# A change to a kernel

A Trainium2 kernel in Tile. Each change is traced through the code before it is run; then its result is given, and at the end why.

## The inputs

From the reference program:

~~~python
D_MODEL = 1024
BATCH = 1
SEQ = 512
DEPTH = 2
N_A = DEPTH // 2
N_B = DEPTH - N_A
PLE_DIM = 256
N_HEADS = 16
HEAD_DIM = 64
ROPE_DIM = 32
QK_DIM = HEAD_DIM + ROPE_DIM
Q_LORA = 384
KV_LORA = 256
MIX_WIDTH = N_HEADS * HEAD_DIM
MLA_IN = Q_LORA + KV_LORA + ROPE_DIM + MIX_WIDTH
SB_IN = 2 * MIX_WIDTH
ROPE_THETA = 10000.0
Q_BLOCK = 128
EPS = 1e-6
kernel_name = "yoco_mla_stickbreaking_hybrid"
_drawn_inputs = setup_inputs
def setup_inputs(seed: int = 0) -> dict:
    key = jax.random.key(seed)
    ks = jax.random.split(key, 24)
    def w(k, shape, fan_in):
        return jax.random.normal(k, shape, jnp.float32) * (fan_in ** -0.5)
    def gain(k, shape):
        return 1.0 + 0.02 * jax.random.normal(k, shape, jnp.float32)
    x = jax.random.normal(ks[0], (BATCH, SEQ, D_MODEL), jnp.float32)
    p = jax.random.normal(ks[1], (DEPTH, BATCH, SEQ, PLE_DIM), jnp.float32)
    offs = jax.random.randint(ks[2], (BATCH, 1), 0, 1024, dtype=jnp.int32)
    positions = offs + jnp.arange(SEQ, dtype=jnp.int32)[None, :]
    return {
        "x": x,
        "p": p,
        "positions": positions,
        "mla_ln_g": gain(ks[3], (N_A, D_MODEL)),
        "mla_w_in": w(ks[4], (N_A, D_MODEL, MLA_IN), D_MODEL),
        "mla_q_norm_g": gain(ks[5], (N_A, Q_LORA)),
        "mla_kv_norm_g": gain(ks[6], (N_A, KV_LORA)),
        "mla_w_q_up": w(ks[7], (N_A, Q_LORA, N_HEADS * QK_DIM), Q_LORA),
        "mla_w_kv_up": w(ks[8], (N_A, KV_LORA, N_HEADS * 2 * HEAD_DIM), KV_LORA),
        "mla_q_head_g": gain(ks[9], (N_A, QK_DIM)),
        "mla_k_head_g": gain(ks[10], (N_A, QK_DIM)),
        "mla_w_out": w(ks[11], (N_A, MIX_WIDTH, D_MODEL), MIX_WIDTH),
        "kv_ln_g": gain(ks[12], (D_MODEL,)),
        "w_kv_shared": w(ks[13], (D_MODEL, 2 * MIX_WIDTH), D_MODEL),
        "sb_ln_g": gain(ks[14], (N_B, D_MODEL)),
        "sb_w_in": w(ks[15], (N_B, D_MODEL, SB_IN), D_MODEL),
        "sb_w_out": w(ks[16], (N_B, MIX_WIDTH, D_MODEL), MIX_WIDTH),
        "ple_w_proj": w(ks[17], (DEPTH, PLE_DIM, D_MODEL), PLE_DIM),
        "ple_w_gate": w(ks[18], (DEPTH, D_MODEL, D_MODEL), D_MODEL),
    }
def setup_inputs(seed=0):
    import zlib
    import numpy as np
    out = dict(_drawn_inputs(seed))
    spreads = {}
    factors = {'mla_ln_g': 8.0,
     'mla_q_norm_g': 8.0,
     'mla_kv_norm_g': 8.0,
     'mla_q_head_g': 8.0,
     'mla_k_head_g': 8.0,
     'kv_ln_g': 8.0,
     'sb_ln_g': 8.0}
    for name, (base, spread) in spreads.items():
        noise = np.random.default_rng([zlib.crc32(name.encode()), seed]).standard_normal(out[name].shape)
        drawn = base * np.exp(spread * noise) if base else spread * noise
        out[name] = __import__('jax').numpy.asarray(drawn.astype(out[name].dtype))
    for name, factor in factors.items():
        out[name] = (out[name] * factor).astype(out[name].dtype)
    return out
~~~

## The kernel

This version passes the check below. Parts that the changes do not touch are left out, as marked.

~~~python
from contextlib import contextmanager
import concourse.bass as bass
from concourse import mybir
from concourse.masks import make_identity
F32 = mybir.dt.float32
F32R = mybir.dt.float32r
BF16 = mybir.dt.bfloat16
I32 = mybir.dt.int32
AF = mybir.ActivationFunctionType
ALU = mybir.AluOpType
AX = mybir.AxisListType
PSUM = bass.MemoryType.PSUM
DRAM = bass.MemoryType.DRAM
P = 128
S = 512
D = 1024
NK = D // P
NT = S // P
NH = 16
HD = 64
RD = 32
QK = HD + RD
QL = 384
KL = 256
GH = 4
NG = NH // GH
EPS = 1e-6
NEG = -1.0e30
NCOL = 29
C_LN, C_QN, C_KVN, C_KVLN, C_SBLN = 0, 8, 11, 13, 21
INV_FREQ = [1.0, 0.5623413324356079, 0.3162277638912201, 0.17782793939113617, 0.10000000149011612,
            0.05623412877321243, 0.03162277862429619, 0.017782794311642647, 0.009999999776482582,
            0.005623413249850273, 0.003162277862429619, 0.0017782794311642647, 0.0010000000474974513,
            0.000562341301701963, 0.0003162277862429619, 0.00017782794020604342]
PTC = 11 * P
WARM = 10
MLA_LEAD = (4, 4, 2)
SB_LEAD = 1
MLA_PRIO = (50, 50, 50, 50)
SB_PRIO = (0, 100, 0, 100)
MLA_FILL = (0, 100)
SB_FILL = (0, 300)
GATES = (4, 1, 1, 2, 0)
HALVES = (0, 0, 2, 6)
EMBEDS = (0, 8, 9)
SPREAD = "gst"
SPREAD_PLE = "gstt"
def _two_pi_parts():
    import math
    rest = 2.0 * math.pi
    parts = []
    for _ in range(2):
        e = math.floor(math.log2(abs(rest)))
        q = 2.0 ** (e - 11)
        c = round(rest / q) * q
        parts.append(c)
        rest -= c
    parts.append(rest)
    return parts
def f32(ap):
    return ap.bitcast(F32)
def trunk_kernel(tc, A):
    from contextlib import ExitStack
    with ExitStack() as ctx:
        Trunk(ctx, tc, A).run()
class Trunk:
    def __init__(self, ctx, tc, A):
        self.tc, self.nc, self.A = tc, tc.nc, A
        self.cp = ctx.enter_context(tc.tile_pool(name="cp", bufs=1))
        self.sp = ctx.enter_context(tc.tile_pool(name="sp", bufs=1))
        self.pp = ctx.enter_context(tc.tile_pool(name="pp", bufs=1, space=PSUM))
        self.dp = ctx.enter_context(tc.tile_pool(name="dp", bufs=1, space=DRAM))
        self.n = 0
    BUFS = {"A": 8, "B": 10, "qk": 8, "hat": 6, "gate": 8, "v": 2, "f": 6, "e": 12, "ws": 3, "wh": 2, "wl": 2, "R": 1,
            "sm": 16, "smg": 3, "g": 2, "s": 2, "t": 3, "o": 1}
    def t(self, shape, dt, tag):
        self.n += 1
        return self.sp.tile(shape, dt, tag=tag, name=f"{tag}{self.n}", bufs=self.BUFS[tag])
    def ps(self, shape, tag):
        self.n += 1
        return self.pp.tile(shape, F32, tag=tag, name=f"{tag}{self.n}", bufs=self.BUFS[tag])
    @contextmanager
    def pri(self, d):
        self.tc.cur_priority += d
        yield
        self.tc.cur_priority -= d
    def gps(self, shape):
        tag = self.cyc[0]
        self.cyc = self.cyc[1:] + tag
        return self.ps(shape, tag)
    def const(self, shape, dt, name):
        return self.cp.tile(shape, dt, tag=name, name=name)
    def mm3(self, ps, wh, wl, xh, xl, first, last):
        mm = self.nc.tensor.matmul
        mm(ps, lhsT=wh, rhs=xh, start=first, stop=False)
        mm(ps, lhsT=wh, rhs=xl, start=False, stop=False)
        mm(ps, lhsT=wl, rhs=xh, start=False, stop=last)
    def split_w(self, src, shape, lo_engine=None):
        nc = self.nc
        lo_engine = lo_engine or self.lo_engine
        wh = self.t(shape, F32R, "wh")
        wl = self.t(shape, F32R, "wl")
        nc.scalar.copy(out=wh, in_=src)
        lo_engine.tensor_tensor(out=wl, in0=src, in1=f32(wh), op=ALU.subtract)
        return wh, wl
    def load_w(self, src, shape):
        ws = self.t(shape, F32, "ws")
        self.nc.sync.dma_start(out=ws, in_=src)
        return ws
    def split_act(self, src, tag, scale=None, lo_engine=None):
        nc = self.nc
        if tag == "A":
            pair = self.t([P, 2, S], F32R, tag)
            hi, lo = pair[:, 0], pair[:, 1]
        else:
            hi, lo = [self.t([P, S], F32R, x) for x in ((tag, tag) if isinstance(tag, str) else tag)]
        if scale is None:
            nc.scalar.copy(out=hi, in_=src)
            (lo_engine or nc.vector).tensor_tensor(out=lo, in0=src, in1=f32(hi), op=ALU.subtract)
        else:
            nc.scalar.activation(hi, src, AF.Copy, scale=scale)
            nc.vector.scalar_tensor_tensor(out=lo, in0=src, scalar=scale, in1=f32(hi), op0=ALU.mult, op1=ALU.subtract)
        return hi, lo
    def gemm(self, w_dram, acts, evac, first=None):
        for m in range(w_dram.shape[0]):
            self.gemm_chunk(w_dram[m], m, acts, evac, k0=first(m) if first else 0)
    def gemm_chunk(self, *args, **kw):
        for _ in self.gemm_gen(*args, **kw):
            pass
    def gemm_gen(self, w_dram, m, acts, evac, gain=None, k0=0, k1=NK, parts=1):
        nc = self.nc
        nk = k1 - k0
        with self.pri(-self.wp):
            ws = self.load_w(w_dram[:, k0:k1], [P, nk, P])
            lo_engine = None
            if gain is not None:
                nc.gpsimd.tensor_tensor(out=ws, in0=ws, in1=gain.unsqueeze(2).to_broadcast((P, nk, P)), op=ALU.mult)
                lo_engine = self.sb_lo
            wh, wl = self.split_w(ws, [P, nk, P], lo_engine)
        w = S // parts
        for i in range(parts):
            cs = slice(i * w, (i + 1) * w)
            ps = self.gps([P, w])
            for k in range(nk):
                xh, xl = acts[k0 + k]
                with self.pri(self.mp):
                    self.mm3(ps, wh[:, k], wl[:, k], xh[:, cs], xl[:, cs], k == 0, k == nk - 1)
                if k == NK // 2 - 1 and k < nk - 1:
                    yield
            with self.pri(-self.wp):
                evac(m, ps, cs) if parts > 1 else evac(m, ps)
    def row_of(self, col):
        nc = self.nc
        ps = self.ps([P, S], "o")
        for t in range(NT):
            nc.tensor.transpose(ps[:, t * P:(t + 1) * P], col[:, t:t + 1].to_broadcast((P, P)), self.ident)
        r = self.t([P, S], F32, "R")
        nc.scalar.copy(out=r, in_=ps)
        return r
    def setup(self):
        nc, A = self.nc, self.A
        self.maskb = self.const([P, S], BF16, "maskb")
        nc.vector.memset(self.maskb, 0.0)
        idle = self.maskb[:, 0:S - P]
        wps = self.ps([P, S - P], "t")
        nc.scalar.activation(self.const([P, 1], F32, "tbl"), idle[:, 0:1], AF.Square)
        for _ in range(WARM):
            nc.tensor.matmul(wps, lhsT=idle[:, 0:P], rhs=idle, start=True, stop=True)
        self.ident = self.const([P, P], F32, "ident")
        make_identity(nc, self.ident)
        self.ones = self.const([P, P], F32, "ones")
        nc.vector.memset(self.ones, 1.0)
        self.mhalf = self.const([P, 1], F32, "mhalf")
        nc.vector.memset(self.mhalf, -0.5)
        self.mask = self.const([P, S], BF16, "mask")
        nc.gpsimd.memset(self.mask, 0.0)
        nc.gpsimd.affine_select(out=self.mask[:, S - P:S], in_=self.mask[:, S - P:S], pattern=[[-1, P]],
                                compare_op=ALU.is_ge, fill=NEG, base=0, channel_multiplier=1)
        nc.gpsimd.affine_select(out=self.maskb[:, S - P:S], in_=self.maskb[:, S - P:S], pattern=[[-1, P]],
                                compare_op=ALU.not_equal, fill=1.0, base=0, channel_multiplier=1)
        self.maskp = self.const([P, 3 * P], BF16, "maskp")
        nc.vector.memset(self.maskp, 0.0)
        for c in (1, 2):
            d = self.maskp[:, c * P:(c + 1) * P]
            nc.gpsimd.affine_select(out=d, in_=d, pattern=[[-1, P]], compare_op=ALU.not_equal, fill=1.0, base=0,
                                    channel_multiplier=1)
        self.pt = []
# ... lines 188 to 194 left out
    def load_small(self):
        nc, A = self.nc, self.A
        self.hg = self.const([QK, 2], F32, "hg")
        nc.sync.dma_start(out=self.hg, in_=A["head_cols"])
        self.grow = self.const([P, 2 * RD], F32, "grow")
        nc.sync.dma_start(out=self.grow, in_=A["rope_gains"].to_broadcast((P, 2 * RD)))
        self.pos = self.const([P, NT], I32, "pos")
        nc.sync.dma_start(out=self.pos, in_=A["positions"])
    def rope_tables(self):
        nc = self.nc
        v = nc.vector
        H = RD // 2
# ... lines 207 to 244 left out
    def rope(self, out, x, ct, st):
        nc = self.nc
        H = RD // 2
        t1 = self.t(list(x.shape), F32, "f")
        if len(x.shape) == 4:
            ct, st = [a.unsqueeze(2).to_broadcast(x.shape) for a in (ct, st)]
        lo, hi = [(slice(None),) * (len(x.shape) - 1) + (q,) for q in (slice(0, H), slice(H, RD))]
        nc.gpsimd.tensor_tensor(out=t1[lo], in0=x[hi], in1=st[lo], op=ALU.mult)
        nc.gpsimd.tensor_tensor(out=t1[hi], in0=x[lo], in1=st[hi], op=ALU.mult)
        nc.gpsimd.tensor_tensor(out=out, in0=x, in1=ct, op=ALU.mult)
        nc.gpsimd.tensor_tensor(out=out, in0=out, in1=t1, op=ALU.add)
    def mla_in(self):
        nc, A = self.nc, self.A
        gc = self.const([P, NCOL], F32, "gc")
        self.gc = gc
        MC = (QL + KL) // P
# ... lines 261 to 265 left out
        def square(k):
            if k == 0:
                nc.scalar.activation(sqx, xss[k], AF.Square)
            else:
                sq = self.t([P, S], F32, "f")
                nc.scalar.activation(sq, xss[k], AF.Square)
                nc.gpsimd.tensor_tensor(out=sqx, in0=sqx, in1=sq, op=ALU.add)
# ... lines 273 to 343 left out
    def k_rope(self):
        nc, v = self.nc, self.nc.vector
        t0, krc = self.krw
        ws = self.load_w(self.A["w_r"], [P, NK, RD])
# ... lines 348 to 371 left out
        self.rope(self.krot, kr, *self.tabs[1])
    def gate_raw(self, R, tag):
        def evac(m, ps):
            g = self.t([P, S], F32, tag)
            self.nc.vector.tensor_tensor(out=g, in0=ps, in1=R, op=ALU.mult)
            self.gates[m] = g
        return evac
    def silu(self, m):
        nc = self.nc
        sg = self.t([P, S], F32, "f")
        nc.scalar.activation(sg, self.gates[m], AF.Sigmoid)
        nc.gpsimd.tensor_tensor(out=self.gates[m], in0=self.gates[m], in1=sg, op=ALU.mult)
    def gated(self, m):
        o = self.outs[m]
        e = self.nc.gpsimd if m < NK - 1 else self.nc.vector
        e.tensor_tensor(out=o, in0=o, in1=self.gates[m], op=ALU.mult)
        self.og[m] = self.split_act(o, "A")
    def mla_group(self, g, res):
        nc, A, v = self.nc, self.A, self.nc.vector
# ... lines 391 to 422 left out
        V = self.t([P, NT, GH, 2 * HD], F32R, "v")
# ... lines 424 to 442 left out
        v.tensor_tensor(out=r4(fb), in0=r4(rk), in1=b4(self.sx), op=ALU.mult)
        eng = v if g < NG - 1 else nc.gpsimd
        for i, k in enumerate(kn):
            hs = slice(2 * i, 2 * i + 2)
            eng.tensor_tensor(out=k[:, :, :, 0:HD], in0=k[:, :, :, 0:HD],
                            in1=r4(fa)[:, :, hs].unsqueeze(3).to_broadcast((P, NT, 2, HD)), op=ALU.mult)
            eng.tensor_tensor(out=k[:, :, :, HD:QK], in0=self.krot.unsqueeze(2).to_broadcast((P, NT, 2, RD)),
                            in1=r4(fb)[:, :, hs].unsqueeze(3).to_broadcast((P, NT, 2, RD)), op=ALU.mult)
        res[:] = [qn, kn, sm, V]
    def v_evac(self, V, ps, scale):
        nc = self.nc
        hi, lo, src = V[:, :, 0:HD], V[:, :, HD:2 * HD], ps
        nc.scalar.activation(hi, src, AF.Copy, scale=scale)
        nc.vector.scalar_tensor_tensor(out=lo, in0=src, scalar=scale, in1=f32(hi), op0=ALU.mult, op1=ALU.subtract)
    def head_t(self, src, hh, scale):
        nc = self.nc
        ps = self.ps([QK, S], "t")
        for t in range(NT):
            nc.tensor.transpose(ps[:, t * P:(t + 1) * P], src[hh // 2][:, t, hh % 2], self.ident)
        hi = self.t([QK, S], F32R, "qk")
        lo = self.t([QK, S], F32R, "qk")
        if scale is None:
            nc.scalar.copy(out=hi, in_=ps)
            nc.vector.tensor_tensor(out=lo, in0=ps, in1=f32(hi), op=ALU.subtract)
        else:
            nc.scalar.activation(hi, ps, AF.Copy, scale=scale)
            nc.vector.scalar_tensor_tensor(out=lo, in0=ps, scalar=scale, in1=f32(hi), op0=ALU.mult, op1=ALU.subtract)
        return hi, lo
    def pt_evac(self, h, u, e, e0=None):
        nc = self.nc
        pt = self.pt[h % 2]
        if u == 0:
            blocks = [(e, c) for c in (2, 0, 1)] if e0 is None else [(e0, 0), (e, 0), (e, 1)]
        else:
            blocks = [(e, c) for c in (1, 0, 2, 3)[:u + 2]]
        ps = self.ps([P, len(blocks), P], "t")
        for i, (src, c) in enumerate(blocks):
            nc.tensor.transpose(ps[:, i], src[:, c * P:(c + 1) * P], self.ident)
        if u == 0:
            views = [x[:, 0:3 * P].rearrange("p (i q) -> p i q", q=P) for x in pt]
        else:
            views = [x[:, 3 * P:PTC].rearrange("p (i q) -> p i q", q=2 * P)[:, 0:u + 2, (u - 1) * P:u * P] for x in pt]
        nc.scalar.copy(out=views[0], in_=ps)
        nc.vector.tensor_tensor(out=views[1], in0=ps, in1=f32(views[0]), op=ALU.subtract)
    def av(self, h, V):
        nc = self.nc
        pt = self.pt[h % 2]
        hh = h % GH
        ps = self.ps([P, S], "o")
        for c in range(NT):
            q0 = (0, 1, 2, 2)[c] * P
            for i, x in enumerate(pt):
                if c == 0:
                    rhs = x[:, 0:10 * P].rearrange("p (i q) -> p i q", q=5 * P)[:, :, 0:2 * P]
                else:
                    rhs = x[:, (2, 7, 9)[c - 1] * P:(5, 9, 11)[c - 1] * P]
                nc.tensor.matmul(ps[:, q0:S], lhsT=V[:, c, hh], rhs=rhs,
                                 start=(c == 0 and i == 0), stop=(c == NT - 1 and i == 1))
        main, rest = (slice(0, HD), slice(HD, P)) if h % 2 == 0 else (slice(HD, P), slice(0, HD))
        if h % 2 == 0:
            self.outs[h // 2] = self.t([P, S], F32, self.out_tag)
        tmp = self.outs[h // 2]
        nc.scalar.copy(out=tmp[main], in_=ps[rest])
        nc.vector.tensor_tensor(out=tmp[main], in0=ps[main], in1=tmp[main], op=ALU.add)
    def mla_prep(self, h, qn, kn, sm, V):
        hh = h % GH
        return self.head_t(qn, hh, self.hs) + self.head_t(kn, hh, None) + (sm, V)
    def mla_front(self, h, j, qh, ql, kh, kl, sm, V):
        nc, v = self.nc, self.nc.vector
# ... lines 512 to 514 left out
        ps = self.ps([P, S], "s")
        self.mm3(ps[:, 0:nn], qh[:, js], ql[:, js], kh[:, 0:nn], kl[:, 0:nn], True, True)
        e = self.t([P, S], F32, "e")
        st = self.t([P, 4], F32, "sm")
        v.tensor_tensor_reduce(out=e[:, 0:n], in0=ps[:, 0:n], in1=self.mask[:, S - n:S], scale=1.0, scalar=-3.0e38,
                               op0=ALU.add, op1=ALU.max, accum_out=st[:, 0:1])
        i = j * GH + h % GH
        v.tensor_scalar(out=st[:, 1:2], in0=st[:, 0:1], scalar1=sm[:, 1, i:i + 1], scalar2=None, op0=ALU.mult)
        nc.scalar.activation(e[:, 0:n], e[:, 0:n], AF.Exp, bias=st[:, 1:2], scale=sm[:, 2, i:i + 1],
                             accum_out=st[:, 2:3])
        v.reciprocal(out=st[:, 3:4], in_=st[:, 2:3])
        if j >= (2 if h < NH // 2 else 0):
            nc.gpsimd.tensor_scalar(out=e[:, 0:n], in0=e[:, 0:n], scalar1=st[:, 3:4], scalar2=1.0,
                                    op0=ALU.mult, op1=ALU.mult)
        else:
            v.tensor_scalar(out=e[:, 0:n], in0=e[:, 0:n], scalar1=st[:, 3:4], scalar2=None, op0=ALU.mult)
        return e
    def sb_group(self, g, res):
        nc, A, v = self.nc, self.A, self.nc.vector
        ks, qs = {}, {}
        def evac(to, tag):
            def f(m, ps):
                r = self.t([P, S], F32, "f")
                v.tensor_tensor(out=r, in0=ps, in1=self.R2, op=ALU.mult)
                to[m] = self.split_act(r, tag)
            return f
        gkv = self.gc[:, C_KVLN:C_KVLN + NK]
        gsb = self.gc[:, C_SBLN:C_SBLN + NK]
        V = self.t([P, NT, GH, 2 * HD], F32R, "v")
        halves = []
        for i in range(2):
            src = self.load_w(A["w_v"][g, i], [P, NK // 2, GH * HD])
            gk = self.gc[:, C_KVLN + i * 4:C_KVLN + i * 4 + 4].unsqueeze(2).to_broadcast((P, 4, GH * HD))
            nc.gpsimd.tensor_tensor(out=src, in0=src, in1=gk, op=ALU.mult)
            halves.append(self.split_w(src, [P, 4, GH * HD], self.sb_lo))
        for t in range(NT):
            ts = slice(t * P, (t + 1) * P)
            ps = self.gps([P, GH, HD])
            for k in range(NK):
                xh, xl = self.x2[k]
                wh, wl = halves[k // 4]
                with self.pri(self.mp):
                    self.mm3(ps, xh[:, ts], xl[:, ts], wh[:, k % 4], wl[:, k % 4], k == 0, k == NK - 1)
            self.v_evac(V[:, t], ps, self.r2[:, t:t + 1])
            yield
        for m in (2 * g, 2 * g + 1):
            yield from self.gemm_gen(A["w_k"][m], m, self.x2, evac(ks, "B"), gkv)
            yield
        for m in (2 * g, 2 * g + 1):
            yield from self.gemm_gen(A["w_sq"][m], m, self.x2, evac(qs, "qk"), gsb)
            yield
        res[:] = [qs, ks, V]
    def sb_scores(self, u, qs, ks):
        nc = self.nc
        ps = [self.ps([P, S], "s") for _ in range(2)]
        parts = [(1, 0, 2), (0, 2, 2)] if u == 0 else [(u + 1, 0, u + 2)]
        terms = [(qs[0], ks[0]), (qs[0], ks[1]), (qs[1], ks[0])]
        for j, c0, nb in parts:
            for i, (q, k) in enumerate(terms):
                for hh in range(2):
                    rows = slice(hh * HD, (hh + 1) * HD)
                    nc.tensor.matmul(ps[hh][:, c0 * P:(c0 + nb) * P], lhsT=q[rows, j * P:(j + 1) * P],
                                     rhs=k[rows, 0:nb * P], start=i == 0, stop=i == 2, tile_position=(hh * HD, 0))
        return ps
    def sb_front(self, u, ps):
        nc, v = self.nc, self.nc.vector
        n = (3, 3, 4)[u] * P
        mask = self.maskp if u == 0 else self.maskb[:, S - n:S]
        oms, bs = [[self.t([P, S + 8], F32, "e") for _ in range(2)] for _ in range(2)]
        for om, p in zip(oms, ps):
            nc.scalar.activation(om[:, 0:n], p[:, 0:n], AF.Sigmoid, scale=-(HD ** -0.5))
            v.memset(om[:, n:n + 1], 0.0)
            if u == 0:
                v.memset(om[:, 2 * P - 1:2 * P], 0.0)
        for b, p in zip(bs, ps):
            nc.scalar.activation(b[:, 0:n], p[:, 0:n], AF.Sigmoid, scale=HD ** -0.5)
            if u == 0:
                v.memset(b[:, 2 * P - 1:2 * P], 0.0)
        for om, b in zip(oms, bs):
            x = om[:, 0:n][:, ::-1]
            v.tensor_tensor_scan(out=x, data0=x, data1=mask[:, ::-1], initial=0.0, op0=ALU.mult, op1=ALU.max)
            nc.gpsimd.tensor_tensor(out=b[:, 0:n], in0=b[:, 0:n], in1=om[:, 1:n + 1], op=ALU.mult)
        return bs
    def sb_layer(self, windows, pair, lead, off):
        hp = self.tc.high_priority
        NU = 3
        GS = NU * GH // 2
        bs = {}
        for i in range(NU * NH // 2 + lead):
            if i < NU * NH // 2:
                m, u = divmod(i, NU)
                g = i // GS
                qs, ks, V = self.groups[g]
                with hp(offset=off[1]):
                    bs[i] = self.sb_front(u, self.sb_scores(u, qs[m], ks[m]))
                n, gen = windows[g]
                for _ in range(n * (i % GS + 1) // GS - n * (i % GS) // GS):
                    next(gen, None)
                if i % GS == GS - 1:
                    for _ in gen:
                        pass
            b = i - lead
            if b >= 0:
                m, u = divmod(b, NU)
                e = bs.pop(b)
                with hp(offset=off[2]):
                    for hh in range(2):
                        self.pt_evac(2 * m + hh, u, e[hh])
                if u == NU - 1:
                    with hp(offset=off[3]):
                        for hh in range(2):
                            self.av(2 * m + hh, self.groups[m // 2][2])
                    pair(m)
    def pp_gemm(self, i):
        nc, A = self.nc, self.A
        pacts = []
        ps = self.load_w(A["pT"][i], [P, 2, S])
        for k in range(2):
            pacts.append(self.split_act(ps[:, k], "B"))
        self.ppt = [None] * NK
        for half in range(2):
            if half:
                big = self.t([P, NK // 2, S], F32, "v")
            wh, wl = self.split_w(self.load_w(A["w_pp"][i, half], [P, 4, 2, P]), [P, 4, 2, P])
            for mc in range(4):
                ps = self.gps([P, S])
                for k in range(2):
                    xh, xl = pacts[k]
                    self.mm3(ps, wh[:, mc, k], wl[:, mc, k], xh, xl, k == 0, k == 1)
                o = self.t([P, S], F32, "B") if half == 0 else big[:, mc]
                nc.scalar.copy(out=o, in_=ps)
                self.ppt[half * 4 + mc] = o
                if mc % 2:
                    yield
    def out_half(self, m, w_out, resid, tag):
        nc = self.nc
        def evac(m, ps):
            xs = self.t([P, S], F32, "f")
            nc.sync.dma_start(out=xs, in_=resid[m])
            self.part[m] = self.t([P, S], F32, tag)
            nc.vector.tensor_tensor(out=self.part[m], in0=ps, in1=xs, op=ALU.add)
        self.gemm_chunk(w_out[m], m, self.og, evac, k0=0, k1=NK // 2)
    def out_ple(self, i, w_out, resid, w_gate, finish, last_parts):
        nc, A, v = self.nc, self.A, self.nc.vector
        x1 = [None] * NK
        big = self.t([P, NK // 2, S], F32, "v")
        full = [big[:, m] if m < NK // 2 else self.t([P, S + 8], F32, "e")[:, 0:S] for m in range(NK)]
        def evac(m, ps):
            src = self.part.get(m)
            if src is None:
                src = self.t([P, S], F32, "f")
                nc.sync.dma_start(out=src, in_=resid[m])
            v.tensor_tensor(out=full[m], in0=ps, in1=src, op=ALU.add)
            x1[m] = self.split_act(full[m], ("qk", "gate"))
        self.lo_engine = v
        self.gemm(w_out, self.og, evac, lambda m: NK // 2 if m in self.part else 0)
        def evac2(m, ps, cs=slice(0, S)):
            g = self.t([P, S], F32, "f")[:, cs]
            nc.scalar.activation(g, ps, AF.Sigmoid)
            e = v if m == NK - 1 else nc.gpsimd
            e.tensor_tensor(out=g, in0=g, in1=self.ppt[m][:, cs], op=ALU.mult)
            v.tensor_tensor(out=g, in0=g, in1=full[m][:, cs], op=ALU.add)
            finish(m, g, cs)
        for m in range(NK):
            self.gemm_chunk(w_gate[m], m, x1, evac2, parts=last_parts if m == NK - 1 else 1)
    def layer(self, windows, prep, front, pair, prep_lead, lead, av_lag, off):
        hp = self.tc.high_priority
        heads, es = {}, {}
        NS = NH * NT
        GS = GH * NT
        done = [0] * NG
        for i in range(-prep_lead, NS + lead + av_lag):
# ... lines 687 to 709 left out
            if 0 <= c < NS and c % NT == NT - 1:
# ... lines 711 to 713 left out
                if h % 2:
                    pair(h // 2)
    def chain(self, *parts):
        for p in parts:
            if callable(p):
                p()
                yield
            else:
                yield from p
                yield
    def run(self):
        nc, A, v = self.nc, self.A, self.nc.vector
        self.lo_engine = nc.vector
        self.cyc = "g"
        self.wp, self.mp = 0, 0
# ... lines 729 to 733 left out
        self.groups = [[] for _ in range(NG)]
        self.out_tag = "f"
        self.part = {}
        def half(m):
            self.out_half(m, A["w_o"][0], self.xres, "gate" if m < NK // 2 else "hat")
        def gate1(m, act):
            yield from self.gemm_gen(A["w_g"][m], m, self.xacts, self.gate_raw(self.R1, "gate"))
            if act:
                self.silu(m)
        def silus():
            for m in range(GATES[0], NK):
                self.silu(m)
        grp = lambda g: self.mla_group(g, self.groups[g])
        self.k_rope()
        self.cyc = SPREAD
        for _ in grp(0):
# ... lines 750 to 753 left out
        windows = []
        self.ppg = self.pp_gemm(0)
        m0 = GATES[0]
        for w in range(NG):
# ... lines 758 to 761 left out
            for m in range(m0, m0 + GATES[w + 1]):
                parts.append(gate1(m, False))
                n += 2
            if m0 < NK and m0 + GATES[w + 1] == NK:
                parts.append(silus)
                n += 1
            m0 += GATES[w + 1]
            for m in range(sum(HALVES[:w]), sum(HALVES[:w + 1])):
                parts.append(lambda m=m: half(m))
                n += 1
            if w == NG - 1:
                pg = lambda: next(self.ppg, None)
                for x in EMBEDS:
                    parts.insert(x, pg)
                    n += 1
            windows.append((n, self.chain(*parts)))
        self.cyc = "g"
        self.wp, self.mp = MLA_FILL
        self.lo_engine = nc.gpsimd
        self.layer(windows, self.mla_prep, self.mla_front, self.gated, *MLA_LEAD, MLA_PRIO)
        self.cyc = SPREAD_PLE
        self.wp, self.mp = 0, 0
        for _ in self.ppg:
            pass
        x2d = self.dp.tile([NK, P, S], F32, tag="x2d", name="x2d")
        self.x2 = [None] * NK
        sqx = self.t([P, S], F32, "f")
        def fin0(m, x, cs):
            nc.sync.dma_start(out=x2d[m], in_=x)
            self.x2[m] = self.split_act(x, "A")
            if m == 0:
                nc.scalar.activation(sqx, x, AF.Square)
            else:
                sq = self.t([P, S], F32, "f")
                nc.scalar.activation(sq, x, AF.Square)
                nc.gpsimd.tensor_tensor(out=sqx, in0=sqx, in1=sq, op=ALU.add)
        self.out_ple(0, A["w_o"][0], self.xres, A["w_pg"][0], fin0, 1)
        sps = self.ps([P, NT], "o")
        for t in range(NT):
            nc.tensor.matmul(sps[:, t:t + 1], lhsT=sqx[:, t * P:(t + 1) * P], rhs=self.ones[:, 0:1],
                             start=True, stop=True)
        r2 = self.const([P, NT], F32, "r2")
        v.tensor_scalar(out=r2, in0=sps, scalar1=1.0 / D, scalar2=EPS, op0=ALU.mult, op1=ALU.add)
        nc.gpsimd.tensor_tensor(out=r2, in0=r2, in1=self.mhalf.to_broadcast((P, NT)), op=ALU.pow)
        self.r2 = r2
        self.R2 = self.row_of(r2)
        self.gates, self.outs, self.og = [[None] * NK for _ in range(3)]
        self.groups = [[] for _ in range(NG)]
        self.out_tag = "gate"
        gsb = self.gc[:, C_SBLN:C_SBLN + NK]
        def gate2(m):
            yield from self.gemm_gen(A["w_sg"][m], m, self.x2, self.gate_raw(self.R2, "f"), gsb)
            self.silu(m)
            if m in ready:
                self.gated(m)
        ready = set()
        def pair2(m):
            ready.add(m)
            if self.gates[m] is not None:
                self.gated(m)
        grp = lambda g: self.sb_group(g, self.groups[g])
        self.cyc = SPREAD
        for _ in grp(0):
            pass
        self.cyc = "g"
        windows = [(12, grp(1)),
                   (14, self.chain(grp(2), gate2(0))),
                   (16, self.chain(grp(3), gate2(1), gate2(2))),
                   (10, self.chain(*[gate2(m) for m in range(3, NK)]))]
        self.part = {}
        self.wp, self.mp = SB_FILL
        self.sb_layer(windows, pair2, SB_LEAD, SB_PRIO)
        self.cyc = SPREAD_PLE
        self.wp, self.mp = 0, 0
        for _ in self.pp_gemm(1):
            pass
        def fin1(m, x, cs):
            nc.sync.dma_start(out=A["out"][m][:, cs], in_=x)
        self.out_ple(1, A["w_o"][1], x2d, A["w_pg"][1], fin1, 2)
def pack(inp):
    import numpy as np
    f = {k: np.asarray(v) for k, v in inp.items()}
    c = np.ascontiguousarray
    def wst(w):
        k, m = w.shape
        return c(w.reshape(k // P, P, m // P, P).transpose(2, 1, 0, 3))
    def cols(g):
        return g.reshape(-1, P).T
    o = {}
    o["xT"] = c(np.concatenate([f["x"][0].T.reshape(NK, P, S), f["mla_ln_g"][0].reshape(NK, P, 1)], axis=2))
# ... lines 852 to 855 left out
    o["head_cols"] = c(np.stack([f["mla_q_head_g"][0], f["mla_k_head_g"][0]], axis=1))
    o["rope_gains"] = c(np.concatenate([f["mla_q_head_g"][0][HD:], f["mla_k_head_g"][0][HD:]])[None])
    w = f["mla_w_in"][0]
    o["w_c"] = c(w[:, :QL + KL]).reshape(NK, P, QL + KL)
    o["w_r"] = c(w[:, QL + KL:QL + KL + RD].reshape(NK, P, RD).transpose(1, 0, 2))
    o["w_g"] = wst(w[:, QL + KL + RD:])
    o["w_q"] = c(f["mla_w_q_up"][0].reshape(3, P, NG, GH * QK).transpose(2, 1, 0, 3))
    kv = f["mla_w_kv_up"][0].reshape(2, P, NG, GH, 2, HD).transpose(2, 1, 0, 4, 3, 5)
    o["w_kv"] = c(kv).reshape(NG, P, 2, 2 * GH * HD)
    o["w_o"] = np.stack([wst(f["mla_w_out"][0]), wst(f["sb_w_out"][0])])
    o["w_pg"] = np.stack([wst(f["ple_w_gate"][i]) for i in range(2)])
    o["w_pp"] = np.stack([c(f["ple_w_proj"][i].reshape(2, P, 2, 4, P).transpose(2, 1, 3, 0, 4)) for i in range(2)])
    o["w_k"] = wst(f["w_kv_shared"][:, :D])
    o["w_v"] = c(f["w_kv_shared"][:, D:].reshape(2, 4, P, NG, GH * HD).transpose(3, 0, 2, 1, 4))
    o["w_sq"] = wst(f["sb_w_in"][0][:, :D])
    o["w_sg"] = wst(f["sb_w_in"][0][:, D:])
    return o
def kernel(**inputs):
    import numpy as np
# ... lines 875 to 879 left out
    A = {}
    for n, a in arrays.items():
        A[n] = nc.dram_tensor(f"in_{n}", a.shape, mybir.dt.from_np(a.dtype), kind="ExternalInput").ap()
    A["out"] = nc.dram_tensor("out", [NK, P, S], F32, kind="ExternalOutput").ap()
# ... lines 884 to 889 left out
~~~

## The check

Each version is built for the chip and then run in the instruction-level simulator with its race detector on. The run must end, and the outputs must be finite and agree with the reference within bounds. A version can fail by a data race, a semaphore race, a deadlock, NaN or inf, wrong values, a read of memory that it has not written, or a refusal by the build. The simulator fills memory that was never written with NaN and refuses most reads of bytes that still belong to an earlier tile. Tile gives a tile its slot at its first write; tiles of one tag take their slots in the order in which the code first writes them, while other ready work may be reordered; a deadlock over slots is found when the kernel is built. The race detector takes semaphore waits and drains, with what follows from them, as order. Queue order serves between TensorE's matmuls and transposes, except in the row-tile case below; on another engine it does not order a compute instruction's write after an earlier compute instruction's read, whatever the distance. It also counts as data races, when nothing orders them, two engines on one PSUM bank and 32-partition quadrant, reads included; two matmuls from different row tiles of one tiling mode into one bank and quadrant; and two Pool instructions in which different Q7 cores both read or both write the same 16 partitions, the cores being counted from each operand's start partition. A wait on an engine's compute instruction covers its earlier compute instructions. Most reads of SBUF or PSUM bytes last written under another tensor's name are refused, padding included.

## Change 1, to the kernel above

~~~diff
--- before.py
+++ after.py
@@ -35,11 +35,8 @@
 PTC = 11 * P
 WARM = 10
 MLA_LEAD = (4, 4, 2)
-SB_LEAD = 1
 MLA_PRIO = (50, 50, 50, 50)
-SB_PRIO = (0, 100, 0, 100)
 MLA_FILL = (0, 100)
-SB_FILL = (0, 300)
 GATES = (4, 1, 1, 2, 0)
 HALVES = (0, 0, 2, 6)
 EMBEDS = (0, 8, 9)
@@ -71,6 +68,8 @@
         self.pp = ctx.enter_context(tc.tile_pool(name="pp", bufs=1, space=PSUM))
         self.dp = ctx.enter_context(tc.tile_pool(name="dp", bufs=1, space=DRAM))
         self.n = 0
+        self.lin = False
+        self.last_pe = None
     BUFS = {"A": 8, "B": 10, "qk": 8, "hat": 6, "gate": 8, "v": 2, "f": 6, "e": 12, "ws": 3, "wh": 2, "wl": 2, "R": 1,
             "sm": 16, "smg": 3, "g": 2, "s": 2, "t": 3, "o": 1}
     def t(self, shape, dt, tag):
@@ -90,8 +89,20 @@
         return self.ps(shape, tag)
     def const(self, shape, dt, name):
         return self.cp.tile(shape, dt, tag=name, name=name)
+    def pe(self, ins):
+        if self.lin:
+            if self.last_pe is not None:
+                self.tc.add_manual_dep(ins.ins, self.last_pe.name,
+                                       mybir.DependencyInfo(mybir.DependencyClass.NoSync, mybir.DependencyReason.DATA),
+                                       reason="order")
+            self.last_pe = ins.ins
+        return ins
+    def mm(self, *a, **kw):
+        return self.pe(self.nc.tensor.matmul(*a, **kw))
+    def tr(self, *a):
+        return self.pe(self.nc.tensor.transpose(*a))
     def mm3(self, ps, wh, wl, xh, xl, first, last):
-        mm = self.nc.tensor.matmul
+        mm = self.mm
         mm(ps, lhsT=wh, rhs=xh, start=first, stop=False)
         mm(ps, lhsT=wh, rhs=xl, start=False, stop=False)
         mm(ps, lhsT=wl, rhs=xh, start=False, stop=last)
@@ -127,7 +138,7 @@
     def gemm_chunk(self, *args, **kw):
         for _ in self.gemm_gen(*args, **kw):
             pass
-    def gemm_gen(self, w_dram, m, acts, evac, gain=None, k0=0, k1=NK, parts=1):
+    def gemm_gen(self, w_dram, m, acts, evac, gain=None, k0=0, k1=NK, parts=1, fine=False):
         nc = self.nc
         nk = k1 - k0
         with self.pri(-self.wp):
@@ -145,7 +156,7 @@
                 xh, xl = acts[k0 + k]
                 with self.pri(self.mp):
                     self.mm3(ps, wh[:, k], wl[:, k], xh[:, cs], xl[:, cs], k == 0, k == nk - 1)
-                if k == NK // 2 - 1 and k < nk - 1:
+                if (fine or k == NK // 2 - 1) and k < nk - 1:
                     yield
             with self.pri(-self.wp):
                 evac(m, ps, cs) if parts > 1 else evac(m, ps)
@@ -477,7 +488,7 @@
             blocks = [(e, c) for c in (1, 0, 2, 3)[:u + 2]]
         ps = self.ps([P, len(blocks), P], "t")
         for i, (src, c) in enumerate(blocks):
-            nc.tensor.transpose(ps[:, i], src[:, c * P:(c + 1) * P], self.ident)
+            self.tr(ps[:, i], src[:, c * P:(c + 1) * P], self.ident)
         if u == 0:
             views = [x[:, 0:3 * P].rearrange("p (i q) -> p i q", q=P) for x in pt]
         else:
@@ -496,7 +507,7 @@
                     rhs = x[:, 0:10 * P].rearrange("p (i q) -> p i q", q=5 * P)[:, :, 0:2 * P]
                 else:
                     rhs = x[:, (2, 7, 9)[c - 1] * P:(5, 9, 11)[c - 1] * P]
-                nc.tensor.matmul(ps[:, q0:S], lhsT=V[:, c, hh], rhs=rhs,
+                self.mm(ps[:, q0:S], lhsT=V[:, c, hh], rhs=rhs,
                                  start=(c == 0 and i == 0), stop=(c == NT - 1 and i == 1))
         main, rest = (slice(0, HD), slice(HD, P)) if h % 2 == 0 else (slice(HD, P), slice(0, HD))
         if h % 2 == 0:
@@ -532,12 +543,12 @@
     def sb_group(self, g, res):
         nc, A, v = self.nc, self.A, self.nc.vector
         ks, qs = {}, {}
-        def evac(to, tag):
-            def f(m, ps):
-                r = self.t([P, S], F32, "f")
-                v.tensor_tensor(out=r, in0=ps, in1=self.R2, op=ALU.mult)
-                to[m] = self.split_act(r, tag)
-            return f
+        def k_evac(m, ps):
+            r = self.t([P, S], F32, "f")
+            v.tensor_tensor(out=r, in0=ps, in1=self.R2, op=ALU.mult)
+            ks[m] = self.split_act(r, "B")
+        def q_evac(m, ps):
+            qs[m] = self.split_act(ps, "qk")
         gkv = self.gc[:, C_KVLN:C_KVLN + NK]
         gsb = self.gc[:, C_SBLN:C_SBLN + NK]
         V = self.t([P, NT, GH, 2 * HD], F32R, "v")
@@ -553,19 +564,19 @@
             for k in range(NK):
                 xh, xl = self.x2[k]
                 wh, wl = halves[k // 4]
-                with self.pri(self.mp):
-                    self.mm3(ps, xh[:, ts], xl[:, ts], wh[:, k % 4], wl[:, k % 4], k == 0, k == NK - 1)
+                self.mm3(ps, xh[:, ts], xl[:, ts], wh[:, k % 4], wl[:, k % 4], k == 0, k == NK - 1)
+                if k % 2 and k < NK - 1:
+                    yield
             self.v_evac(V[:, t], ps, self.r2[:, t:t + 1])
             yield
         for m in (2 * g, 2 * g + 1):
-            yield from self.gemm_gen(A["w_k"][m], m, self.x2, evac(ks, "B"), gkv)
+            yield from self.gemm_gen(A["w_k"][m], m, self.x2, k_evac, gkv, fine=True)
             yield
         for m in (2 * g, 2 * g + 1):
-            yield from self.gemm_gen(A["w_sq"][m], m, self.x2, evac(qs, "qk"), gsb)
+            yield from self.gemm_gen(A["w_sq"][m], m, self.x2, q_evac, gsb, fine=True)
             yield
         res[:] = [qs, ks, V]
     def sb_scores(self, u, qs, ks):
-        nc = self.nc
         ps = [self.ps([P, S], "s") for _ in range(2)]
         parts = [(1, 0, 2), (0, 2, 2)] if u == 0 else [(u + 1, 0, u + 2)]
         terms = [(qs[0], ks[0]), (qs[0], ks[1]), (qs[1], ks[0])]
@@ -573,21 +584,24 @@
             for i, (q, k) in enumerate(terms):
                 for hh in range(2):
                     rows = slice(hh * HD, (hh + 1) * HD)
-                    nc.tensor.matmul(ps[hh][:, c0 * P:(c0 + nb) * P], lhsT=q[rows, j * P:(j + 1) * P],
-                                     rhs=k[rows, 0:nb * P], start=i == 0, stop=i == 2, tile_position=(hh * HD, 0))
+                    self.mm(ps[hh][:, c0 * P:(c0 + nb) * P], lhsT=q[rows, j * P:(j + 1) * P],
+                            rhs=k[rows, 0:nb * P], start=i == 0, stop=i == 2, tile_position=(hh * HD, 0))
         return ps
     def sb_front(self, u, ps):
         nc, v = self.nc, self.nc.vector
         n = (3, 3, 4)[u] * P
         mask = self.maskp if u == 0 else self.maskb[:, S - n:S]
+        spans = [(1, 0, 2 * P), (0, 2 * P, n)] if u == 0 else [(u + 1, 0, n)]
         oms, bs = [[self.t([P, S + 8], F32, "e") for _ in range(2)] for _ in range(2)]
         for om, p in zip(oms, ps):
-            nc.scalar.activation(om[:, 0:n], p[:, 0:n], AF.Sigmoid, scale=-(HD ** -0.5))
+            for j, a, z in spans:
+                nc.scalar.activation(om[:, a:z], p[:, a:z], AF.Sigmoid, scale=self.qsc[:, 0, j:j + 1])
             v.memset(om[:, n:n + 1], 0.0)
             if u == 0:
                 v.memset(om[:, 2 * P - 1:2 * P], 0.0)
         for b, p in zip(bs, ps):
-            nc.scalar.activation(b[:, 0:n], p[:, 0:n], AF.Sigmoid, scale=HD ** -0.5)
+            for j, a, z in spans:
+                nc.scalar.activation(b[:, a:z], p[:, a:z], AF.Sigmoid, scale=self.qsc[:, 1, j:j + 1])
             if u == 0:
                 v.memset(b[:, 2 * P - 1:2 * P], 0.0)
         for om, b in zip(oms, bs):
@@ -595,44 +609,55 @@
             v.tensor_tensor_scan(out=x, data0=x, data1=mask[:, ::-1], initial=0.0, op0=ALU.mult, op1=ALU.max)
             nc.gpsimd.tensor_tensor(out=b[:, 0:n], in0=b[:, 0:n], in1=om[:, 1:n + 1], op=ALU.mult)
         return bs
-    def sb_layer(self, windows, pair, lead, off):
-        hp = self.tc.high_priority
+    def sb_layer(self, windows, pair):
         NU = 3
         GS = NU * GH // 2
-        bs = {}
-        for i in range(NU * NH // 2 + lead):
-            if i < NU * NH // 2:
+        N = NU * NH // 2
+        bs, ready = {}, None
+        for i in range(N + 2):
+            n, gen = windows[min(i // GS, len(windows) - 1)]
+            turns = GS if i < N else 2
+            step = i % GS if i < N else i - N
+            quota = n * (step + 1) // turns - n * step // turns
+            marks = [quota * x // 6 for x in range(7)]
+            def fill(a, z):
+                for _ in range(marks[z] - marks[a]):
+                    next(gen, None)
+            if i < N:
                 m, u = divmod(i, NU)
-                g = i // GS
-                qs, ks, V = self.groups[g]
-                with hp(offset=off[1]):
-                    bs[i] = self.sb_front(u, self.sb_scores(u, qs[m], ks[m]))
-                n, gen = windows[g]
-                for _ in range(n * (i % GS + 1) // GS - n * (i % GS) // GS):
-                    next(gen, None)
-                if i % GS == GS - 1:
-                    for _ in gen:
-                        pass
-            b = i - lead
-            if b >= 0:
-                m, u = divmod(b, NU)
+                qs, ks, V = self.groups[i // GS]
+                bs[i] = self.sb_front(u, self.sb_scores(u, qs[m], ks[m]))
+            fill(0, 1)
+            if ready is not None:
+                self.av(2 * ready, self.groups[ready // 2][2])
+            fill(1, 3)
+            b = i - 1
+            if 0 <= b < N:
                 e = bs.pop(b)
-                with hp(offset=off[2]):
-                    for hh in range(2):
-                        self.pt_evac(2 * m + hh, u, e[hh])
-                if u == NU - 1:
-                    with hp(offset=off[3]):
-                        for hh in range(2):
-                            self.av(2 * m + hh, self.groups[m // 2][2])
-                    pair(m)
-    def pp_gemm(self, i):
+                self.pt_evac(2 * (b // NU), b % NU, e[0])
+            fill(3, 4)
+            if ready is not None:
+                self.av(2 * ready + 1, self.groups[ready // 2][2])
+                pair(ready)
+                ready = None
+            fill(4, 5)
+            if 0 <= b < N:
+                self.pt_evac(2 * (b // NU) + 1, b % NU, e[1])
+                if b % NU == NU - 1:
+                    ready = b // NU
+            fill(5, 6)
+            if i < N and i % GS == GS - 1 or i == N + 1:
+                for _ in gen:
+                    pass
+    def pp_gemm(self, i, halves=(0, 1), early="B", fine=False):
         nc, A = self.nc, self.A
         pacts = []
         ps = self.load_w(A["pT"][i], [P, 2, S])
         for k in range(2):
             pacts.append(self.split_act(ps[:, k], "B"))
-        self.ppt = [None] * NK
-        for half in range(2):
+        if halves[0] == 0:
+            self.ppt = [None] * NK
+        for half in halves:
             if half:
                 big = self.t([P, NK // 2, S], F32, "v")
             wh, wl = self.split_w(self.load_w(A["w_pp"][i, half], [P, 4, 2, P]), [P, 4, 2, P])
@@ -641,10 +666,12 @@
                 for k in range(2):
                     xh, xl = pacts[k]
                     self.mm3(ps, wh[:, mc, k], wl[:, mc, k], xh, xl, k == 0, k == 1)
-                o = self.t([P, S], F32, "B") if half == 0 else big[:, mc]
+                    if fine and k == 0:
+                        yield
+                o = self.t([P, S], F32, early) if half == 0 else big[:, mc]
                 nc.scalar.copy(out=o, in_=ps)
                 self.ppt[half * 4 + mc] = o
-                if mc % 2:
+                if fine or mc % 2:
                     yield
     def out_half(self, m, w_out, resid, tag):
         nc = self.nc
@@ -796,6 +823,8 @@
                 nc.scalar.activation(sq, x, AF.Square)
                 nc.gpsimd.tensor_tensor(out=sqx, in0=sqx, in1=sq, op=ALU.add)
         self.out_ple(0, A["w_o"][0], self.xres, A["w_pg"][0], fin0, 1)
+        for _ in self.pp_gemm(1, (0,), "hat"):
+            pass
         sps = self.ps([P, NT], "o")
         for t in range(NT):
             nc.tensor.matmul(sps[:, t:t + 1], lhsT=sqx[:, t * P:(t + 1) * P], rhs=self.ones[:, 0:1],
@@ -805,12 +834,15 @@
         nc.gpsimd.tensor_tensor(out=r2, in0=r2, in1=self.mhalf.to_broadcast((P, NT)), op=ALU.pow)
         self.r2 = r2
         self.R2 = self.row_of(r2)
+        self.qsc = self.const([P, 2, NT], F32, "qsc")
+        for i, x in enumerate((-(HD ** -0.5), HD ** -0.5)):
+            v.tensor_scalar(out=self.qsc[:, i], in0=r2, scalar1=x, scalar2=None, op0=ALU.mult)
         self.gates, self.outs, self.og = [[None] * NK for _ in range(3)]
         self.groups = [[] for _ in range(NG)]
         self.out_tag = "gate"
         gsb = self.gc[:, C_SBLN:C_SBLN + NK]
         def gate2(m):
-            yield from self.gemm_gen(A["w_sg"][m], m, self.x2, self.gate_raw(self.R2, "f"), gsb)
+            yield from self.gemm_gen(A["w_sg"][m], m, self.x2, self.gate_raw(self.R2, "f"), gsb, fine=True)
             self.silu(m)
             if m in ready:
                 self.gated(m)
@@ -824,17 +856,16 @@
         for _ in grp(0):
             pass
         self.cyc = "g"
-        windows = [(12, grp(1)),
-                   (14, self.chain(grp(2), gate2(0))),
-                   (16, self.chain(grp(3), gate2(1), gate2(2))),
-                   (10, self.chain(*[gate2(m) for m in range(3, NK)]))]
         self.part = {}
-        self.wp, self.mp = SB_FILL
-        self.sb_layer(windows, pair2, SB_LEAD, SB_PRIO)
+        windows = [(56, self.chain(grp(1), gate2(0))),
+                   (56, self.chain(grp(2), gate2(1))),
+                   (64, self.chain(grp(3), gate2(2), gate2(3))),
+                   (32, self.chain(*[gate2(m) for m in range(4, NK)])),
+                   (8, self.pp_gemm(1, (1,), fine=True))]
+        self.lin = True
+        self.sb_layer(windows, pair2)
+        self.lin = False
         self.cyc = SPREAD_PLE
-        self.wp, self.mp = 0, 0
-        for _ in self.pp_gemm(1):
-            pass
         def fin1(m, x, cs):
             nc.sync.dma_start(out=A["out"][m][:, cs], in_=x)
         self.out_ple(1, A["w_o"][1], x2d, A["w_pg"][1], fin1, 2)
~~~

### Trace

1. The hunks in order.
 - Constants: `SB_LEAD`, `SB_PRIO` and `SB_FILL` go. `self.lin` and `self.last_pe` come in.
 - `pe`, `mm` and `tr` wrap the TensorE calls. While `self.lin` is set, each one gets a NoSync edge to the previous one.
 - `mm3`, `pt_evac`, `av` and `sb_scores` go through these wrappers.
 - `gemm_gen` gains `fine`, a yield after every k but the last.
 - `sb_group`: q is split straight from PSUM into "qk". The V loop yields at k = 1, 3, 5 and after `v_evac`.
 - `sb_front`: scales come from `self.qsc`, by query block.
 - `sb_layer`: new loop with `fill`, `av` delayed by one unit, two extra turns.
 - `pp_gemm`: `halves`, `early`, `fine`. Half 0 now runs before the SB layer into "hat". Half 1 runs as the fifth window into "v" and "B".
 - `run`: `qsc`, new windows, `lin` on around `sb_layer`.

2. Edge direction. `add_manual_dep(ins.ins, self.last_pe.name, ...)` hangs on the new instruction a dependency on the older one by name, with class NoSync. In the SB layer the TensorE stream is therefore the code order exactly. No semaphore goes with it, and none was removed. MATMULs complete in program order (the Trainium skill, "TensorE: Matmul & The Clock Gate"). What is lost is the scheduler's freedom to put a later ready matmul before one that waits for a slot.

3. New operands. `qsc` is a [P, 2, NT] F32 const, both halves written by `v.tensor_scalar` from `r2` before the layer. `scale=self.qsc[:, 0, j:j+1]` is a [P, 1] pointer operand, which ACTIVATE accepts. Score rows are queries of block j, since `lhsT=q[rows, j * P:(j + 1) * P]`, so the per-partition factor r2[:, j] replaces R2 on q. For u = 0 the spans are (1, 0, 256) and (0, 256, 384), matching `parts` (1, 0, 2) and (0, 2, 2). For u = 2 the span is (3, 0, 512). The values agree.

4. Does the early half 0 of `pp_gemm(1, ...)` upset its tags? It takes four "hat" slots of six, which no SB code uses, after `out_ple(0, ...)` has read the parts. `self.ppt = [None] * NK` runs only when `halves[0] == 0`, after the closures of layer 0 are traced. The late call leaves entries 0 to 3 in place. Closed by `if halves[0] == 0:`.

5. The loop by hand: NU = 3, GS = 6, N = 24, so i runs 0 to 25. At i = 0, b = -1 and only scores and fill run. A pair m finishes its transposes at b = 3m + 2, i = 3m + 3, which sets `ready`. `av` follows at i = 3m + 4. For m = 7 that is i = 25, the last trip. At i = 4, `av(0)` reads pt[0] before `pt_evac(2, 0)` writes it, and `av(1)` reads pt[1] before `pt_evac(3, 0)` does. The pt contents stay right.

6. Does "A" block the line? All eight slots hold x2 until the matmuls of `gate2(7)`. og tiles wait for them, and the outs in "gate" stay live meanwhile. Eight outs fit in eight slots, and no TensorE instruction before `out_ple(1, ...)` reads og. No cycle here.

7. "B" and "qk": group 2's ks and qs need group 0's, last read by scores at i = 5. They are written from i = 6 on, later in TensorE order. "e" has 12 slots with four per front, and bs(i-2) are freed by `pt_evac` at i - 1. Fine as well.

8. "v" has two slots. V0 is made by grp(0) and V1 in window 0. V2 belongs to `grp(2)`, which starts at i = 6. Who frees a slot for V2? V0 is last read by `av(3)` (m = 1), which step 5 puts at i = 7. V1 lasts until m = 3. So the first write of V2, `nc.scalar.activation(hi, src, ...)` in `v_evac` for t = 0, cannot start before `av(3)` is done.

9. How far does TensorE code go in grp(2) before `av(3)`? Window 1 has n = 56. At i = 6 the quota is 56*1//6 = 9, with marks 0, 1, 3, 4, 6, 7, 9. The V loop uses four turns per t: turns 1-4 are t = 0, 5-8 are t = 1, and turn 9 opens t = 2 with `ps = self.gps([P, GH, HD])` and the matmuls of k = 0 and 1. Turn 9 falls in `fill(5, 6)` of i = 6. At i = 7 the quota is 18 - 9 = 9: one turn before `av(2)`, three before the transposes, two more before `av(3)`. `av(3)` therefore comes after turn 15, when t = 2 is complete and t = 3 is mostly issued.

10. Which bank does t = 2 need? `self.cyc = "g"`, and "g" has two buffers. t = 0 and t = 1 hold both. Each is released only after its `v_evac` has read it, because both the ScalarE copy and the VectorE subtraction read `ps` and write V2.

11. Closing the ring: the first matmul of t = 2 waits for a "g" slot, hence for `v_evac` of t = 0. That waits for a "v" slot, hence for `av(3)`. By the chain of `pe`, `av(3)` stands behind the first matmul of t = 2. Can anything break it? The other "v" slot is V1, with later readers still. The transposes of i = 7 and the scores use "t" and "s" and free neither. In the earlier version `av(3)` could be scheduled ahead of the blocked matmul, since no edge tied them. Now it cannot, on any schedule.

12. Remaining places. Window 4 yields eight times (two per mc), equal to its n. Its "v" tile needs V2 freed, whose last reader `av(11)` is at i = 19, so that would have been fine. `sb_scores` keeps its two row tiles in separate "s" tiles, hence separate banks. Lines of `run` are partly left out (`sb_lo`), and the ring does not rest on them.

13. Weighing: one fault was found, and it depends on no timing: two "v" slots, two "g" slots and a fixed TensorE order form a cycle at i = 6 to 7. No numeric fault or race appears ahead of it. The forecast is that slot allocation stops with a deadlock, most likely while the kernel is being built.

Verdict before the run: it deadlocks (chance of passing: 4 in 100).

### Result

The version deadlocked.

~~~text
DeadlockException: Deadlock detected!
Tile wh977_4887 (needed by I-4889, InstTensorCopy from kernel.py::114) is waiting for a slot of tag 'wh' of pool 'sp' (bufs=2); all of that tag's slots are held by wh954_4694, wh957_4701.
Tile ws1020_5114 (needed by I-5115, InstDMACopy from kernel.py::119) is waiting for a slot of tag 'ws' of pool 'sp' (bufs=3); all of that tag's slots are held by ws1005_5037, ws976_4884, ws990_4950.
Tile v952_4690 (needed by I-4730, InstActivation from kernel.py::466) is waiting for a slot of tag 'v' of pool 'sp' (bufs=2); all of that tag's slots are held by v816_3826, v859_4133.
Tile g963_4773 (needed by I-4774, InstMatmult from kernel.py::101) is waiting for a slot of tag 'g' of pool 'pp' (bufs=2); all of that tag's slots are held by g959_4705, g961_4739.
Tile A945_4651 (needed by I-4652, InstTensorCopy from kernel.py::129) is waiting for a slot of tag 'A' of pool 'sp' (bufs=8); all of that tag's slots are held by A747_3458, A753_3498, A760_3540, A767_3582, A774_3624, A781_3666, A788_3708, A795_3750.
If the tiles on a line above must be live at the same time, raise bufs= for their tag or give some of them another tag.
  line 915, in kernel: with tile.TileContext(nc, schedule_with_timeline_sim=True) as tc:
~~~

## Trying a fix

Step 11 found this ring. In the message, v952 is V2, kept out by v816 (V0) and v859 (V1); g959 and g961 are its blocks 0 and 1, g963 its block 2. `grp(2)` must start later, and `grp(3)`, which waits for V1, likewise.

~~~diff
--- before.py
+++ after.py
@@ -859,6 +859,6 @@
         self.part = {}
         windows = [(56, self.chain(grp(1), gate2(0))),
-                   (56, self.chain(grp(2), gate2(1))),
-                   (64, self.chain(grp(3), gate2(2), gate2(3))),
+                   (56, self.chain(gate2(1), grp(2))),
+                   (64, self.chain(gate2(2), gate2(3), grp(3))),
                    (32, self.chain(*[gate2(m) for m in range(4, NK)])),
                    (8, self.pp_gemm(1, (1,), fine=True))]
~~~

A gate takes eight turns. V2's block 2 now opens at turn 17, while `av(3)` follows turn 15. V3's block 2 opens at turn 25, while `av(7)` follows turn 17, so one gate ahead would not do there. Added live gates fit in six "f" slots, and the drains still finish each group in its window. The first margin is narrow; a ring hidden in left-out lines is the remaining risk, judged small. Chance of passing: 87 in 100.

The patched version passed the check.

The run confirms that starting `grp(2)` and `grp(3)` later closes the ring; the patched version was not run on a chip. The patch cures the fault and keeps the chain and the fine turns. It gives up starting either group's V work at its window's first turn. The two lines were tested together, so neither is proven alone. A third "v" buffer is another place, if the left-out space total allows it.

## Why change 1 failed

The rule comes from `bufs` and from the edges that `pe` adds: under a fixed TensorE order, the last reader of a slot must be traced before the matmul whose PSUM slot waits, through an evacuation, for that reader. Before the change nothing chained them, and window 1's quota at i = 6 was 14*1//6 = 2 turns, exactly t = 0 and t = 1, with `av(3)` traced later in the same trip and t = 2 only in the next.

On a chip. The build stops while the instructions are being ordered, so no program exists and nothing reaches a chip.

The trace in hindsight. Steps 8 to 11 decided it, and their turns and marks hold on a recount.

The trace did not follow `grp(3)` against `av(7)`. At i = 12 to 13 the same ring stood in the failing version: t = 2 opened at turn 9, and `av(7)` came after turn 17. The patched version moves that group as well. Step 12's finding that window 4's "v" tile is fine agrees with the passing run.

To carry over. When a change fixes the order of one engine's instructions and interleaves a generator more finely, count for each tag how many tiles the generator opens before the traced last reader that frees the slot its evacuation needs. Here two "g" tiles were allowed and a third was opened first. Repeat the count in every window, since each has its own quota.
